# A change to a kernel

A Trainium2 kernel in Tile. Each change is traced through the code before it is run; then its result is given, and at the end why.

## The inputs

From the reference program:

~~~python
D_MODEL = 1024
BATCH = 1
SEQ = 2048
DEPTH = 1
DEC_BATCH = 8
DEC_SEQ = 8
PAST_LEN = 4096
PAGE_SIZE = 128
HEAD_DIM = 64
ATT_HEADS = (D_MODEL // 2) // HEAD_DIM
ATT_KV_HEADS = ATT_HEADS // 4
ATT_GROUP = ATT_HEADS // ATT_KV_HEADS
WINDOW = 128
ATT_BLOCK = WINDOW
ROPE_THETA = 10000.0
GLA_HEADS = 4
GLA_DK = (D_MODEL // 4) // GLA_HEADS
GLA_DV = (D_MODEL // 2) // GLA_HEADS
GLA_RANK = 16
GLA_GATE_TEMP = 16.0
GLA_CHUNK = 16
D_FF = 4 * D_MODEL
ATT_WIDTH = ATT_HEADS * HEAD_DIM
KV_WIDTH = ATT_KV_HEADS * HEAD_DIM
GLA_KW = GLA_HEADS * GLA_DK
GLA_VW = GLA_HEADS * GLA_DV
MIX_WIDTH = ATT_WIDTH + GLA_VW
IN_WIDTH = ATT_WIDTH + 2 * KV_WIDTH + 2 * GLA_KW + 2 * GLA_VW + GLA_RANK
EPS = 1e-6
kernel_name = "hymba_swa_sink_gla_sandwich_step"
_drawn_inputs = setup_inputs
def setup_inputs(seed: int = 0) -> dict:
    key = jax.random.key(seed)
    ks = jax.random.split(key, 20)
    nrm = jax.random.normal
    f32 = jnp.float32
    return {
        "x_prompt": nrm(ks[0], (BATCH, SEQ, D_MODEL), f32),
        "x_sample": nrm(ks[1], (DEC_BATCH, DEC_SEQ, D_MODEL), f32),
        "cache_k": nrm(ks[2], (DEPTH, DEC_BATCH, WINDOW, ATT_KV_HEADS, HEAD_DIM), f32),
        "cache_v": nrm(ks[3], (DEPTH, DEC_BATCH, WINDOW, ATT_KV_HEADS, HEAD_DIM), f32),
        "state_gla": nrm(ks[4], (DEPTH, DEC_BATCH, GLA_HEADS, GLA_DK, GLA_DV), f32),
        "w_in": nrm(ks[5], (DEPTH, D_MODEL, IN_WIDTH), f32) * D_MODEL ** -0.5,
        "w_gk2": nrm(ks[6], (DEPTH, GLA_RANK, GLA_KW), f32) * GLA_RANK ** -0.5,
        "b_gk": 0.02 * nrm(ks[7], (DEPTH, GLA_KW), f32),
        "g_gla": 1.0 + 0.05 * nrm(ks[8], (DEPTH, GLA_DV), f32),
        "sinks": 0.5 * nrm(ks[9], (DEPTH, ATT_HEADS), f32),
        "w_out": nrm(ks[10], (DEPTH, MIX_WIDTH, D_MODEL), f32) * MIX_WIDTH ** -0.5,
        "g_mix_pre": 1.0 + 0.05 * nrm(ks[11], (DEPTH, D_MODEL), f32),
        "g_mix_post": 1.0 + 0.05 * nrm(ks[12], (DEPTH, D_MODEL), f32),
        "g_ffn_pre": 1.0 + 0.05 * nrm(ks[13], (DEPTH, D_MODEL), f32),
        "g_ffn_post": 1.0 + 0.05 * nrm(ks[14], (DEPTH, D_MODEL), f32),
        "w_up": nrm(ks[15], (DEPTH, D_MODEL, D_FF), f32) * D_MODEL ** -0.5,
        "w_down": nrm(ks[16], (DEPTH, D_FF, D_MODEL), f32) * D_FF ** -0.5,
    }
def setup_inputs(seed=0):
    import zlib
    import numpy as np
    out = dict(_drawn_inputs(seed))
    spreads = {}
    factors = {'b_gk': 6.329, 'sinks': 8.0}
    for name, (base, spread) in spreads.items():
        noise = np.random.default_rng([zlib.crc32(name.encode()), seed]).standard_normal(out[name].shape)
        drawn = base * np.exp(spread * noise) if base else spread * noise
        out[name] = jnp.asarray(drawn.astype(out[name].dtype))
    for name, factor in factors.items():
        out[name] = (out[name] * factor).astype(out[name].dtype)
    return out
~~~

## The kernel

This version passes the check below. Parts that the changes do not touch are left out, as marked.

~~~python
from collections import deque
from contextlib import ExitStack
from itertools import chain, cycle, islice
import numpy as np
import concourse.bass as bass
import concourse.tile as tile
from concourse import mybir
from concourse.masks import make_identity
from concourse._compat import with_exitstack
F32 = mybir.dt.float32
F32R = mybir.dt.float32r
U8 = mybir.dt.uint8
# ... lines 13 to 17 left out
P = 128
D = 1024
KT = D // P
T = 2048
NB = T // P
# ... lines 23 to 25 left out
HD = 64
# ... lines 27 to 30 left out
NTILE = NB + 1
A_W = 768
A_N = 384
G_W = 1552
# ... lines 35 to 50 left out
G_EARLY, G_LATE = (3, 0), (1, 2)
# ... lines 52 to 58 left out
G_ORDER = (3, 0, 1, 2)
# ... lines 60 to 62 left out
B_ORDER = (*(j + b for j in range(4) for b in (0, 4)), NB, *(j + b for j in range(4) for b in (8, 12)))
def _level_tables(n, seg, levels):
    p = np.arange(n)
    k, t = p[:, None], p[None, :]
    same = (k // seg) == (t // seg)
    cols, masks = [], []
    for b in levels:
        start = t // (2 * b) * (2 * b)
        right = (t % (2 * b)) >= b
        cols.append(np.where(right, (k >= start + b) & (k <= t), (k > t) & (k < start + b)))
        mask = ((k // (2 * b)) == (t // (2 * b))) & ((k % (2 * b)) < b)
        masks.append(mask[:, right[0]])
    cols.append(same & (k <= t))
# ... lines 76 to 91 left out
    _, suf, msk = _level_tables(P, P, LEVELS)
# ... lines 93 to 112 left out
def f32(ap):
    return ap.bitcast(F32)
class InOrder:
    def __init__(self, tc, engine):
        self.tc, self.engine, self.last = tc, engine, None
    def __getattr__(self, name):
        call = getattr(self.engine, name)
        def queued(*a, **k):
            ins = call(*a, **k)
            if self.last is not None:
                how = mybir.DependencyInfo(mybir.DependencyClass.NoSync, mybir.DependencyReason.DATA)
                self.tc.add_manual_dep(ins.ins, self.last, how, reason="in order")
            self.last = ins.ins.name
            return ins
        return queued
@with_exitstack
def hybrid_step_kernel(ctx: ExitStack, tc: tile.TileContext, I, O):
# ... lines 130 to 138 left out
    nc.scalar.preload_act_table_set("natural_log_exp_and_others")
    def rows(i):
        return min(P, NTOK - i * P)
    def x_rows(i):
        return xp[i * P : (i + 1) * P, :] if i < NB else xs
    def y_rows(i):
        return yp[i * P : (i + 1) * P, :] if i < NB else ys
    te, ac, dv = (InOrder(tc, engine) for engine in (nc.tensor, nc.scalar, nc.vector))
    def open_pool(name, side="left"):
# ... lines 148 to 154 stand in the diff
    ps = ctx.enter_context(tc.tile_pool(name="ps", bufs=1, space=PSUM))
    cpool = ctx.enter_context(tc.tile_pool(name="cpool", bufs=1))
    dpool = ctx.enter_context(tc.tile_pool(name="dpool", bufs=1, space=DRAM))
    mix_d = [dpool.tile([P, KT, rows(i)], F32, name=f"mix_d{i}") for i in range(NTILE)]
    xt_d = [dpool.tile([P, 2, KT, rows(i)], F32, name=f"xt_d{i}") for i in range(NTILE)]
    h_d = [dpool.tile([P, 7, KT // 2, BT], F32, name=f"h_d{sb}") for sb in range(NSB)]
    s_d = [[dpool.tile([P, 7, BT], F32, name=f"s_d{sb}_{fc}") for fc in range(NFC)] for sb in range(NSB)]
    t_d = [dpool.tile([P, 4, 512], F32, name=f"t_d{fc}") for fc in range(NFC)]
    sm_d = dpool.tile([P, NFC, 2, 2 * NS], F32, name="sm_d")
    new_d = {name: dpool.tile([NS, P], F32, name=f"new_{name}") for name in "kv"}
    x1_d = [dpool.tile([rows(i), D], F32, name=f"x1_d{i}") for i in range(NTILE)]
# ... lines 166 to 179 left out
    def folded(out, p_, scalar=nc.scalar, vector=nc.vector):
        scalar.activation(out, p_[NS:], AF.Copy)
        vector.tensor_tensor(out, out, p_[:NS], op=ALU.add)
        return out
    def split_copy(hi, lo, src, vector=nc.vector):
        nc.scalar.activation(hi, src, AF.Copy)
        vector.tensor_tensor(lo, src, f32(hi), op=ALU.subtract)
    def split_gained(wh, wl, raw, k):
        g = gcol[:, k : k + 1]
        ac.activation(wh, raw, AF.Copy, scale=g)
        dv.scalar_tensor_tensor(wl, raw, g, f32(wh), op0=ALU.mult, op1=ALU.subtract)
    def load_raw(stg, k, c0, n, name, tag="w_raw", bufs=2):
        raw = stg.tile([P, n], F32, tag=tag, name=f"{name}_raw{k}", bufs=bufs)
        nc.sync.dma_start(raw, w_in[k * P : (k + 1) * P, c0 : c0 + n])
        return raw
    def three(ps, lh, ll, rh, rl, first, last, engine=nc.tensor):
        engine.matmul(ps, lh, rh, start=first, stop=False)
        engine.matmul(ps, lh, rl, start=False, stop=False)
        engine.matmul(ps, ll, rh, start=False, stop=last)
# ... lines 199 to 204 left out
    def open_gw(chunks):
        p_ = open_pool(f"g_w{chunks[0]}", "right")
        for c in chunks:
            gw[c] = (p_, *(p_.tile([P, KT, G_PAD[c]], F32R, tag=f"w{c}{u}", name=f"wg{c}_{u}") for u in range(2)))
        return p_
    def load_gw(c, k, *stage):
        return c, k, load_raw(sp, k, A_W + G_AT[c], g_width(c), f"wg{c}", *stage)
    def split_gw(c, k, raw):
        hi, lo = (t[:, k, : g_width(c)] for t in gw[c][1:])
        if c in G_LATE:
            split_gained(hi, lo, raw, k)
            return
        nc.gpsimd.tensor_tensor(raw, raw, gcol[:, k : k + 1].to_broadcast([P, g_width(c)]), op=ALU.mult)
        ac.activation(hi, raw, AF.Copy)
        nc.gpsimd.tensor_tensor(lo, raw, f32(hi), op=ALU.subtract)
# ... lines 220 to 234 left out
    def load_x(i):
        xs_in[i] = x = sp.tile([P, D], F32, tag="x", name=f"x_{i}", bufs=2)
# ... lines 237 to 241 left out
    def x_half(i, h, kind="d"):
# ... lines 243 to 245 left out
        kk = slice(h * 4, h * 4 + 4)
# ... lines 247 to 249 left out
        hi, lo = (t[:, kk, :n] for t in xTs[i])
        return (
            lambda: ac.activation(hi, pt[:, :, :n], AF.Copy),
            lambda: dv.tensor_tensor(lo, pt[:, :, :n], f32(hi), op=ALU.subtract),
        )
    def x_norm(i):
        n = rows(i)
        for u in range(2):
            stores.append((xt_d[i][:, u], f32(xTs[i][u][:, :, :n])))
        junk = sp.tile([P, D], mybir.dt.bfloat16, tag="kc", name=f"junk_{i}", bufs=1)
        ssq = sp.tile([P, 1], F32, tag="ssq", name=f"ssq_{i}", bufs=2)
        ac.activation(junk[:n], xs_in[i][:n], AF.Square, accum_out=ssq[:n])
        return lambda: rsqrt_mean(sp, rstd_all[:n, i : i + 1], ssq[:n], n, D, vector=dv)
# ... lines 263 to 266 left out
    def project(i, c, kind="a", wide=0):
        n = rows(i)
        xh, xl = xTs[i]
        p_ = bank([P, 512], kind, f"proj_{i}_{c}")
        proj[i, c] = p_
        cc = slice(c * A_N, (c + 1) * A_N)
        order = [(k, u) for u in range(3) for k in range(wide)] + [(k, u) for k in range(wide, KT) for u in range(3)]
        for k, u in order:
            x, w = ((xh, wh), (xh, wl), (xl, wh))[u]
            te.matmul(
                p_[:n, :A_N], x[:, k, :n], w[:, k, cc], start=k + u == 0, stop=k == KT - 1 and u == 2
# ... lines 278 to 281 left out
    def take_first(i):
        n = rows(i)
        qks[i] = sp.tile([P, 10, HD], F32, tag="qk", name=f"qk_{i}", bufs=2)
        scaled(qks[i].rearrange("p h d -> p (h d)")[:n, :A_N], i, proj.pop((i, 0))[:n, :A_N])
    def take_rest(i):
        n = rows(i)
        p_ = proj.pop((i, 1))
        w = 640 - A_N
        scaled(qks[i].rearrange("p h d -> p (h d)")[:n, A_N:640], i, p_[:n, :w])
        vps = p_[:n, w:A_N]
# ... lines 292 to 299 left out
        if i == NB - 1:
            vo = sp.tile([P, P], F32, tag="kc", name="vo", bufs=1)
            scaled(vo, i, p_[:n, w:A_N])
            stores.append((O["v_win_prompt"][0, 0].rearrange("w h d -> w (h d)"), vo))
        rs = rstd_all[:n, i : i + 1]
        return lambda: dv.scalar_tensor_tensor(vl, vps, rs, f32(vh), op0=ALU.mult, op1=ALU.subtract)
    def rotate(i, engine=nc.gpsimd):
        n = rows(i)
        qk, rope = qks.pop(i), ropes.pop(i)
# ... lines 309 to 328 left out
    half_of = slice(HD), slice(HD, P)
    def heads_T(i):
        n, rot = rows(i), rots.pop(i)
        if i == NB - 1:
            stores.append((O["k_win_prompt"][0, 0].rearrange("w h d -> w (h d)"), rot[:, 4].rearrange("p r d -> p (r d)")))
        if i == NB:
            for name, new in (("k", rot[:, 4].rearrange("p r d -> p (r d)")), ("v", vals[i])):
                stores.append((new_d[name], new[:NS]))
# ... lines 337 to 349 left out
        ks = sp.tile([P, 2, 2, P], F32R, tag="kh", name=f"kh_{i}", bufs=2)
        kl = sp.tile([P, 2, 2, P], F32R, tag="kl", name=f"kl_{i}", bufs=2)
        ac.activation(qs[0][half_of[0]], pq[half_of[0]], AF.Copy, scale=-0.125)
        for r in range(2):
            ac.activation(ks[half_of[r], r, 1, :], pk[half_of[r]], AF.Copy)
            if i > 0:
                nc.gpsimd.tensor_copy(ks[half_of[1 - r], r, 1, :], f32(ks[half_of[r], r, 1, :]))
            else:
                ac.activation(ks[half_of[1 - r], r, 1, :], pk[half_of[r]], AF.Copy)
        if i > 0:
            nc.gpsimd.tensor_copy(ks[:, :, 0, :], f32(heads[i - 1][1][:, :, 1, :]))
            nc.gpsimd.tensor_copy(kl[:, :, 0, :], f32(heads[i - 1][2][:, :, 1, :]))
        heads[i] = qs, ks, kl
        def lo(r):
            dv.tensor_tensor(kl[half_of[r], r, 1, :], pk[half_of[r]], f32(ks[half_of[r], r, 1, :]), op=ALU.subtract)
# ... lines 365 to 368 left out
        return {
            "lo0": lambda: lo(0),
            "hi1": lambda: ac.activation(qs[1][half_of[1]], pq[half_of[1]], AF.Copy, scale=-0.125),
            "lo1": lambda: lo(1),
        }
    def unit(i, r, jj, mo):
# ... lines 375 to 382 left out
        qs, ks, kl = heads[i]
        kh, kl = (t[:, r].rearrange("p a k -> p (a k)")[:, 2 * P - nk :] for t in (ks, kl))
# ... lines 385 to 421 left out
        both, hi, lo = ([v[:, r, u] for v in vs] for u in (slice(2), 0, 1))
        both = [v.rearrange("p u d -> p (u d)") for v in both]
        out = mo[rr, jj * 2 : jj * 2 + 2].rearrange("p j q -> p (j q)")
        if nkt == 1:
            te.matmul(av[:HD], hi[0], ph[:, 0], start=True, stop=False)
            te.matmul(av[:HD], hi[0], pl[:, 0], start=False, stop=False)
            te.matmul(av[:HD], lo[0], ph[:, 0], start=False, stop=True)
            yield
            ac.activation(out, av[:HD], AF.Copy)
        else:
            te.matmul(av, both[0], ph[:, 0], start=True, stop=False)
            for kt in range(2):
                te.matmul(av[:HD], hi[kt], pl[:, kt], start=False, stop=False)
# ... lines 435 to 440 left out
        if (r, jj) == (1, 1):
            stores.append((mix_d[i][:, 0:4, :], mo))
        yield
    def sample_unit(c, r, cached, kcs, mo):
        yield
        qs, kns = heads[NB]
        rr = slice(r * HD, (r + 1) * HD)
# ... lines 448 to 456 left out
        for b4 in range(4):
            b = c * 4 + b4
            lq = qs[rr, b].rearrange("p j t -> p (j t)")
            o_ = slice(b4 * 32, b4 * 32 + 32)
# ... lines 461 to 489 left out
        for b4 in range(4):
            o_ = slice(b4 * 32, b4 * 32 + 32)
# ... lines 492 to 497 left out
        if (c, r) == (1, 1):
            stores.append((mix_d[NB][:, 0:4, :], mo))
# ... lines 500 to 506 left out
    def projecting(i, xT, chunks, act=nc.scalar):
        n = rows(i)
        for c in chunks:
            p_ = bank([P, 512], "a", f"gproj_{i}_{c}")
            _, wh, wl = gw[c]
            products = ((xT[1], wh), (xT[1], wl)) if i == NB else ((xT[0], wh), (xT[0], wl), (xT[1], wh))
            for k in range(KT):
                for u, (x, w) in enumerate(products):
                    te.matmul(
                        p_[:, : g_width(c)], x[:, k, :], w[:, k, : g_width(c)],
# ... lines 517 to 529 left out
    def load_consts():
        raw = [gp_pool.tile([P, G_W], F32, tag="gp", name=f"c_raw{u}", bufs=2) for u in range(2)]
# ... lines 532 to 535 left out
        at = [0]
# ... lines 537 to 558 left out
    def run(products, n=None):
        deque(products if n is None else islice(products, n), 0)
    def start():
        nonlocal sink
        raws = {}
        def raw(c, k):
            tag, bufs = stages[(c * KT + k) % len(stages)]
            raws[c, k] = load_raw(sp, k, c * A_N, A_N, f"wa{c}", tag, bufs)
        def split(c, k):
            cc = slice(c * A_N, (c + 1) * A_N)
# ... lines 569 to 637 left out
        te.matmul(pj, sel, sinkj, start=True, stop=True)
        ac.activation(sinkp, pj, AF.Copy)
        run(fill, A_LEAD)
    def split_some(n):
        for _ in range(min(n, len(weights))):
            c, k, raw, stage = weights.popleft()
# ... lines 644 to 646 left out
    early, late = (deque((c, k) for c in cs for k in range(KT)) for cs in (G_EARLY, G_LATE))
# ... lines 648 to 666 left out
    for i in range(NB):
# ... lines 668 to 699 left out
        for u in range(4):
# ... lines 701 to 704 left out
            later = next(queue)
            next(later)
            run(fill, A_FILL[u][0])
            next(behind, None)
            next(behind, None)
            run(fill, A_FILL[u][1])
            if u < 2 and new:
                hi, todo[f"x{u}"] = x_half(i + 3, u)
                hi()
            elif u == 2:
                todo.update(heads_T(i + 1))
            do(u, "X")
            run(fill, A_FILL[u][2])
# ... lines 718 to 725 left out
            behind, now, ahead = now, ahead, later
# ... lines 727 to 729 left out
    fill = chain(fill, *(projecting(t, gxTs[t], G_LATE, ac) for t in G_FIRST))
    for n in range(4):
        later = next(queue, None)
# ... lines 733 to 736 left out
        run(fill, 10)
# ... lines 738 to 742 left out
        if later:
            next(later)
        run(fill, 13)
# ... lines 746 to 751 left out
        behind, now, ahead = now, ahead, later
    next(behind)
    run(fill, 8)
    run(behind)
    store()
    run(fill)
# ... lines 758 to 776 left out
    befores, afters = places("before", [P, 2, P]), places("after", [P, 2, P])
    qks = places("qk", [P, 2, 2, P], 2)
    zts, lhs, lls = places("zt", [P, 256], 2), places("lh", [P, 256], 2, F32R), places("ll", [P, 256], 2, F32R)
    def x_place(name, shape=(P, KT, P), kind=F32R):
        return [sp.tile(list(shape), kind, tag=f"gx{u}", name=f"gx{u}_{name}", bufs=2) for u in range(2)]
    x_first = x_place(G_NEXT[0])
# ... lines 783 to 809 left out
        for _ in range(S_WAIT[0] if i == NB else 1):
# ... lines 811 to 847 left out
    def leveled(xk, xq, dec, qk, l, b, n):
        dl, dr = halves(dec[:, :, l, :], b)
        if xk is not None:
            nc.vector.tensor_tensor(halves(xk[:, :, l, :n], b)[0], dl, halves(qk[:, :, 0, :], b)[0], op=ALU.mult)
        qr = halves(qk[:, :, 1, :], b)[1]
        for r in range(2):
            rr = slice(r * HD, (r + 1) * HD)
# ... lines 855 to 857 left out
    def level_sums(before, after, dec, l, b):
        left, right = halves(dec[:, :, l, :], b)
        (bl, br), al = halves(before, b), halves(after, b)[0]
# ... lines 861 to 878 left out
    def finish_out(i, og_src, sg, n, kind):
# ... lines 880 to 891 left out
        for _ in range(S_WAIT[1] if i == NB else 1):
# ... lines 893 to 896 left out
        if i == NB - 1:
            hi, lo = late_mix
            nc.vector.tensor_copy(hi, pt)
            nc.vector.tensor_tensor(lo, pt, f32(hi), op=ALU.subtract)
        else:
            mo = next(mos)
            nc.scalar.activation(mo[:, :, :n], pt[:, :, :n], AF.Copy)
            nc.sync.dma_start(mix_d[i][:, 4:8, :], mo[:, :, :n])
    def decayed(i, gp):
        assert (i, 3) in projected
        parts = yield from decays(i, gp, P)
# ... lines 908 to 911 left out
        before, after = next(befores), next(afters)
        nc.vector.tensor_copy(before, tT)
        nc.gpsimd.memset(after, 0.0)
        pre[i] = *parts[1:], before, after
    def gla(i, gp, og=iter(())):
        assert {(i, 0), (i, 1)} <= projected
        lh, ll, before, after = pre.pop(i)
# ... lines 919 to 922 left out
        deque(og, 0)
        kd = next(kds)
        e_ = bank([P, 256], "d", f"es_{i}")
        te.matmul(e_, suf, lh, start=True, stop=False)
        te.matmul(e_, suf, ll, start=False, stop=True)
        ex = nc.scalar.activation(kd, e_, AF.Exp, scale=1.0 / 16)
        nc.gpsimd.tensor_tensor(kd, kd, gp[:, 256:512], op=ALU.mult)
        with tc.issue_after(ex.ins):
            sg = gate(i, gp, P)
        at = AT
        put_diagonal(i, at, gp, P)
        for l, b in enumerate(LEVELS):
            level_sums(before, after, dec, l, b)
            leveled(XK if l else None, XQ, dec, qk, l, b, P)
        yield G_FILL[1], 2
        following = decayed(i + 1, gps[i + 1]) if i < NB - 1 else iter(())
# ... lines 939 to 942 left out
        for l0 in range(0, NL, 2):
# ... lines 944 to 946 left out
            for l in range(l0, min(l0 + 2, NL)):
                for g in range(2):
                    hh = slice(2 * g, 2 * g + 2)
# ... lines 950 to 953 left out
                    for u, uu in enumerate(half_of):
# ... lines 955 to 966 left out
            for l in range(l0, min(l0 + 2, NL)):
                if l == NL - 1:
                    for g in range(2):
                        hh = slice(2 * g, 2 * g + 2)
                        nc.scalar.activation(at[:HD, hh, HD:], gm[half_of[g], l - l0, hh], AF.Copy)
                    continue
                for u, uu in enumerate(half_of):
                    put_level(at[uu, :, uu], gm[uu, l - l0, :, u * 32 : u * 32 + 32], msk[uu, l, u * 32 : u * 32 + 32], LEVELS[l], HD)
        So, Sn = S[i % 2], S[(i + 1) % 2]
        for g in range(2):
            for r in range(2):
                rr, cc = slice(r * HD, (r + 1) * HD), slice(r * P, (r + 1) * P)
                nc.vector.scalar_tensor_tensor(
                    Sn[rr, g, cc], So[rr, g, cc], dec[rr, g, NL, P - 1 : P], ds[rr, g],
# ... lines 981 to 984 left out
        for g in range(2):
            hh = slice(2 * g, 2 * g + 2)
# ... lines 987 to 992 left out
        ogs_of[i] = og = finish_out(i, lambda h: o_[:, h, :], sg, P, "e")
        if i == NB - 1:
            yield from og
# ... lines 996 to 1000 left out
    def gla_sample(gp):
# ... lines 1002 to 1006 left out
        _, lh, ll = yield from decays(i, gp, NS, "b")
# ... lines 1008 to 1022 left out
        for l, b in enumerate(S_LEVELS):
            leveled(s_xk, s_xq, s_dec, qk, l, b, NS)
        for r in range(2):
            rr = slice(r * HD, (r + 1) * HD)
# ... lines 1027 to 1033 left out
        for l, b in enumerate(S_LEVELS):
# ... lines 1035 to 1041 left out
        for g in range(2):
            oe = bank([P, 2, NS], "b", f"s_oe{g}")
            for b in range(DB):
                bb = slice(b * DT, (b + 1) * DT)
# ... lines 1046 to 1049 left out
            for b2 in range(DB // 2):
# ... lines 1051 to 1055 left out
                for u in range(2):
                    for r, rr in enumerate(half_of):
                        h = 2 * g + r
                        te.matmul(ds[rr, u], s_kx[:, u, rr], gv[:, h * P : (h + 1) * P], start=True, stop=True)
                dst = s0[:, b2 * 2 : b2 * 2 + 2, :]
                nc.vector.tensor_tensor(dst, dst, ds, op=ALU.add)
            nc.sync.dma_start(O["gla_sample"][0, :, 2 * g : 2 * g + 2].rearrange("b h k v -> (h k) b v"), s0)
            if g == 0:
                nc.sync.dma_start(s0, state[1])
                for _ in range(S_WAIT[2]):
                    yield
        yield
        ob = bank([P, 4, P], "b", "s_ob")
# ... lines 1069 to 1076 stand in the diff
        nc.sync.dma_start(f32(m[:, 0, :ks, :n]), mix_d[i][:, :ks])
        if i == NB:
            split_copy(m[:, 1, :, :NS], m[:, 1, :, NS:], f32(m[:, 0, :, :NS]))
            return m[:, 1], None
        split_copy(m[:, 1, :ks, :n], m[:, 2, :ks, :n], f32(m[:, 0, :ks, :n]))
        parts = [[m[:, u, k, :n] for k in range(ks)] for u in (1, 2)]
        if i == NB - 1:
# ... lines 1084 to 1093 stand in the diff
                    products = [(mh[:, k], w) for w in wo[k]]
                else:
                    products = (mh[k], wo[k][0]), (mh[k], wo[k][1]), (ml[k], wo[k][0])
                for u, (x, w) in enumerate(products):
                    te.matmul(p_, x, w[:, cc], start=k + u == 0, stop=k == KT - 1 and u == len(products) - 1)
                    yield
            banks.append(p_)
    def out_proj(i):
        banks = []
        for _ in out_projecting(nc.tensor, i, banks):
            pass
        return banks
    def load_wo(ks, c):
        parts = [gw[c][0].tile([P, 3, D], F32R, tag=f"w{c}{u}", name=f"wo{u}_{c}") for u in range(2)]
        if len(ks) == 2:
            late_mix.extend(t[:, 2, :512].rearrange("p (h t) -> p h t", h=4) for t in parts)
        for n, k in enumerate(ks):
            wo[k] = [t[:, n, :] for t in parts]
            raw = raws[k % 4]
            if k < 4:
                for r in range(2):
                    e0 = r * 256 + k * HD
                    nc.sync.dma_start(raw[r * HD : (r + 1) * HD], w_out[e0 : e0 + HD, :])
            else:
                nc.sync.dma_start(raw, w_out[k * P : (k + 1) * P, :])
            split_copy(*wo[k], raw)
            yield
    def products():
        xT = {G_NEXT[0]: load_T(G_NEXT[0], x_first)}
# ... lines 1123 to 1129 stand in the diff
                        next(loads, None)
# ... lines 1131 to 1150 stand in the diff
    side = iter(())
    gps[NB] = gp_s
    for i in range(NB):
        parts = [gla(i, gps[i], ogs_of.pop(i - 1, iter(())))]
        if i == 0:
            parts = [(n or (12, True) for n in decayed(i, gps[i])), *parts]
        for n, free in chain.from_iterable(parts):
            deque(islice(fill, n // 2), 0)
            for _ in range(free):
                next(side, None)
            deque(islice(fill, n - n // 2), 0)
        if i == 0:
            side = gla_sample(gp_s[:NS])
    deque(fill, 0)
# ... lines 1165 to 1169 left out
    H = {}
    def h_place(sb, p):
        H[p] = [h_pools[p].tile([P, KT // 2, BT], F32R, tag=f"h{p}{u}", name=f"H{p}{u}_{sb}", bufs=1) for u in range(2)]
    def open_pools(to, names, label, side="left"):
        to.update({name: open_pool(f"{label}_{name}", side) for name in names})
    def close_pools(pools, names=None):
        for name in list(pools)[::-1] if names is None else names[::-1]:
            pools.pop(name).release()
# ... lines 1178 to 1180 left out
    open_pools(U, ("raw", "xs", "ah", "al", "bh", "bl", "st1", "t"), "u")
# ... lines 1182 to 1190 left out
    gpost, gpre = (t_place(u, [P, D], name) for u, name in enumerate(("gpost", "gpre")))
    for t, name in ((gpost, "g_mix_post"), (gpre, "g_ffn_pre")):
        nc.sync.dma_start(t, I[name][0].partition_broadcast(P))
    def load_x(i, sync=nc.sync):
        if i == B_ORDER[-1]:
            x = s_first[:, 4:6].rearrange("p a t -> p (a t)")
            return x, sync.dma_start(x, x_rows(i))
        x = R["x"].tile([P, D], F32, tag="x", name=f"bx_{i}", bufs=2)
        return x, sync.dma_start(x[: rows(i)], x_rows(i))
# ... lines 1200 to 1207 stand in the diff
        at, pair = B_ORDER.index(i), i in B_ORDER[-2:]
        x = res_x.pop(i, None) or load_x(i)[0]
        ssq = ends[at % 2]
        if i == B_ORDER[-1]:
            x1 = s_second[:, 4:6].rearrange("p a t -> p (a t)")
        else:
            x1 = hs_pool.tile([P, D], F32, tag=f"h{at % 2}", name=f"x1_{i}", bufs=1)
        if i == NB:
            banks = [folded(x1[:NS, c * 512 : (c + 1) * 512], p_) for c, p_ in enumerate(banks)]
# ... lines 1217 to 1219 left out
        for c in range(2):
            cc = slice(c * 512, (c + 1) * 512)
            scalar.activation(junk[:n, cc], banks[c][:n], AF.Square, accum_out=ssq[:n, c : c + 1])
        vector.tensor_tensor(ssq[:n, 0:1], ssq[:n, 0:1], ssq[:n, 1:2], op=ALU.add)
        rs = ssq[:, 3:5]
        rsqrt_mean(edge, rs[:n, 0:1], ssq[:n, 0:1], n, D, vector=vector)
        yield
        for c in range(2):
            cc = slice(c * 512, (c + 1) * 512)
            vector.scalar_tensor_tensor(
                x1[:n, cc], banks[c][:n], rs[:n, 0:1], gpost[:n, cc], op0=ALU.mult, op1=ALU.mult
# ... lines 1231 to 1235 left out
        rsqrt_mean(edge, rs[:n, 1:2], ssq[:n, 2:3], n, D, vector=vector)
# ... lines 1237 to 1240 left out
        q = slice(j * P, (j + 1) * P)
        if pair:
            sums[i] = t_place(0, [P, 2, BT], "ht_last") if second else s_second[:, 2:4]
        elif i < NB and not second and i:
            sums_place(sb, j)
        for h in range(2):
            kk = slice(h * 4, h * 4 + 4)
            if kinds is None:
                pt = next_bank("cdce", f"xnT_{i}_{h}")
            else:
                pt = bank([P, 512], kinds[h], f"xnT_{i}_{h}")
# ... lines 1252 to 1254 left out
            if i == NB:
                split_copy(xsT[:, kk, :NS], xsT[:, kk, NS:], pt[:, :, :NS], vector)
                continue
            if pair:
# ... lines 1259 to 1262 left out
            if sb == 0 and not second:
                split_copy(H[h + 1][0][:, :, q], H[h + 1][1][:, :, q], pt, vector)
        if pair:
            part = slice(2, 3) if second else slice(0, 2)
# ... lines 1267 to 1269 left out
        if pair and second:
            (a0, a1), (a6, a2) = ([sums[u][:, h] for h in range(2)] for u in B_ORDER[-2:])
# ... lines 1272 to 1278 left out
        if i == NB or not second or pair:
# ... lines 1280 to 1282 left out
        kept = slice(2 * (sb == 0), 7)
        sync.dma_start(h_d[sb][:, kept, :, q], ht[:, kept])
    h_raws = {}
    def fetch_h(sb, p, staged=False):
# ... lines 1287 to 1291 left out
        for u, raw in enumerate(h_raws[p]):
            sy.dma_start(raw, h_d[sb][:, p - 1, 2 * u : 2 * u + 2])
    def split_h(p, staged=None):
        if staged is not None:
            h_place(staged, p)
        for u, raw in enumerate(h_raws.pop(p)):
            split_by(ac, dv, *(t[:, 2 * u : 2 * u + 2] for t in H[p]), raw)
    raws, halves_ = {}, {}
    def load_up(g):
# ... lines 1301 to 1303 left out
        raws[g] = [
            (hs_pool if other else U["raw"]).tile(
                [P, KT // 2, FC], F32, tag=f"{'h' if other else 'raw'}{c}", name=f"raw{c}_{g}", bufs=1
# ... lines 1307 to 1309 left out
        for c, raw in enumerate(raws[g]):
            sy.dma_start(raw, src[:, 4 * c : 4 * c + 4])
    def split_by(scalar, vector, hi, lo, src):
        scalar.activation(hi, src, AF.Copy)
        vector.tensor_tensor(lo, src, f32(hi), op=ALU.subtract)
    def split_up(g, which, scalar=ac, vector=dv):
# ... lines 1316 to 1319 left out
        split_by(scalar, vector, *parts, raws[g][which][:, :, :w])
    def quarters(g):
        return [[raw[:, :, u * P : (u + 1) * P] for u in range(2)] for raw in raws[g]]
# ... lines 1323 to 1325 left out
        dv.tensor_tensor(t[:, :, 0], a21, a22, op=ALU.add)
        dv.tensor_tensor(t[:, :, 1], a11, a21, op=ALU.subtract)
    def sums_24(g):
        (a11, a21), (a12, a22) = quarters(g)
        t = sums[g]
        dv.tensor_tensor(t[:, :, 0], t[:, :, 0], a11, op=ALU.subtract)
        dv.tensor_tensor(t[:, :, 1], a12, t[:, :, 0], op=ALU.subtract)
    def split_sums(g, n):
        halves_[g, n] = parts = [
# ... lines 1335 to 1343 stand in the diff
            split_up(0, 1, nc.scalar, nc.vector)
            (a11, a21), (a12, a22) = quarters(0)
            halves_[0, 13] = [
                U[f"s13{u}"].tile([P, KT // 2, 2, P], F32R, tag="s", name=f"s13{u}_0", bufs=1) for u in "hl"
            ]
            nc.vector.tensor_tensor(a22, a21, a22, op=ALU.add)
            nc.vector.tensor_tensor(a21, a11, a21, op=ALU.subtract)
            for n_, src in enumerate((a22, a21)):
                split_by(nc.scalar, nc.vector, *(t[:, :, n_] for t in halves_[0, 13]), src)
            nc.vector.tensor_tensor(a22, a22, a11, op=ALU.subtract)
            nc.vector.tensor_tensor(a12, a12, a22, op=ALU.subtract)
    res = residual(*early.pop(0), sync=sy)
    run(res, 5)
    mh, ml = mixes.pop(B_ORDER[-1], None) or load_mix(B_ORDER[-1])
    last_banks = [next_bank("aabb", f"out_{B_ORDER[-1]}_{c}") for c in range(2)]
    for k in range(KT):
        for c in range(2):
            for u, (x, w) in enumerate(((mh[k], wo[k][0]), (mh[k], wo[k][1]), (ml[k], wo[k][0]))):
                te.matmul(
                    last_banks[c], x, w[:, c * 512 : (c + 1) * 512], start=k + u == 0, stop=k == KT - 1 and u == 2,
                    skip_group_check=True,
                )
    for p_ in w_pools[::-1]:
        p_.release()
# ... lines 1368 to 1372 left out
    run(res)
    res_11 = residual(*early.pop(0), ac, dv, te, sy)
    run(res_11, 3)
    fetch_h(0, 6)
    s_first, s_second = (U[f"st{u}"].tile([P, 7, BT], F32, tag="st", name=f"st_{u}", bufs=1) for u in range(2))
    res_x[B_ORDER[-1]] = load_x(B_ORDER[-1], sy)[0]
# ... lines 1379 to 1381 left out
    run(res_11, 1)
# ... lines 1383 to 1386 left out
    res = residual(B_ORDER[-1], last_banks, ac, dv, te, sy, "ec")
    def weight(g, p, u, k):
# ... lines 1389 to 1392 left out
        return t[:, k, (slice(P), slice(P, FC), slice(FC))[cols]]
    t_raws, first_sums = {}, sum(g < NFC for g, _ in SUM_AT)
    def load_down(k):
        fc, half = divmod(k, 2)
        t_raws[k] = t = t_place(half, [P, 2, 2, FC], f"t_{k}")
        cols = slice(half * FC, (half + 1) * FC)
# ... lines 1399 to 1401 left out
    def sum_down(g, at):
        if (g, at) not in SUM_AT:
# ... lines 1404 to 1406 left out
        t = t_raws.pop(k).rearrange("p u c d -> p (u c) d")
# ... lines 1408 to 1412 left out
    def squared(t, src=None):
        ac.activation(t, t if src is None else src, AF.Relu)
        ac.activation(t, t, AF.Square)
    kept = []
    def up(g, before):
# ... lines 1418 to 1420 left out
        X, Z, Y, V = (bank([P, BT], kind, f"u{kind}_{g}") for kind in ("ab"[first], "c", "ba"[first], "de"[g % 2]))
        sam = bank([P, BT], "b", f"sam_{fc}") if sb == 0 else None
        for p in UP_FIRST if first else UP_ORDER:
            if 0 < p < 8:
                out = {1: X, 2: X, 5: Z, 3: Z, 7: V, 4: V, 6: Y}[p]
                hi, lo = H[p]
                for k in range(KT // 2):
                    for u, (a, b) in enumerate(((0, hi), (0, lo), (1, hi))):
                        te.matmul(
                            out, weight(g, p, a, k), b[:, k], start=p in (1, 5, 7, 6) and k + u == 0,
                            stop=k == KT // 2 - 1 and u == 2, skip_group_check=True,
# ... lines 1432 to 1434 left out
            elif sb == 0 and p < 9:
                sample_up(fc, p // 8, sam)
            if p == 1:
# ... lines 1438 to 1443 left out
                if g != NFC:
                    deque(before, 0)
# ... lines 1446 to 1449 left out
                elif more:
                    sums_13(g + 1)
                if g == 1:
                    run(res)
# ... lines 1454 to 1458 left out
            elif p == 5:
                if g % NFC != 1:
                    ac.activation(s[:, 3], Z, AF.Copy)
                if first:
                    run(res, 1)
                    split_h(3)
            elif p == 7:
# ... lines 1466 to 1471 left out
                if first:
                    run(res, 1)
                elif more:
                    split_sums(g + 1, 13)
            elif p == 0 and first:
                run(res_11)
                load_up(1)
                run(res, 1)
            elif p == 0 and more:
                split_up(g + 1, 0)
            elif p == 6:
# ... lines 1483 to 1487 left out
                elif more:
                    sums_24(g + 1)
            elif p == 3:
# ... lines 1491 to 1494 left out
                if first:
                    split_up(1, 0)
                    run(res, 1)
            elif p == 8 and sb == 0:
                both = U["sam"].tile([P, FC], F32, tag="sam", name=f"both_{fc}", bufs=1)
                ac.activation(both, sam[:, :FC], AF.Copy)
                if first:
                    run(res, 1)
            elif p == 2:
                squared(s[:, 0], X)
                if first:
# ... lines 1506 to 1509 left out
                    for n, src in enumerate((a22, a12)):
# ... lines 1511 to 1513 left out
            elif p == 9 and sb == 0:
# ... lines 1515 to 1520 left out
        if first:
            sums_13(1)
            split_sums(1, 13)
            run(res, 1)
            sums_24(1)
            split_sums(1, 24)
        if g == NFC:
            deque(before, 0)
# ... lines 1529 to 1540 left out
        def end():
# ... lines 1542 to 1549 left out
            else:
                kept.append(s)
        return end()
    def sample_up(fc, c, sam):
        for k in range(KT // 2):
            for u in range(2):
                te.matmul(
                    sam[:, :FC], xsT[:, 4 * c + k, :], weight(fc, 8 * c, u, k), start=c + k + u == 0,
                    stop=c == 1 and k == KT // 2 - 1 and u == 1, skip_group_check=True,
# ... lines 1559 to 1568 left out
    def down_place(n, which):
        home, tag = ((("raw", "raw0"), ("xs", "x"), ("h", "h1"), ("bh", "w")), (("raw", "raw1"), ("h", "h0"), ("ah", "w"), ("bl", "w")))[which][n % 4]
# ... lines 1571 to 1573 left out
    def down_fetch(n):
# ... lines 1575 to 1578 left out
        raw_parts[n] = [f32(lo) for hi, lo in parts[n]]
# ... lines 1580 to 1587 left out
    def down_split(n, scalar=ac, vector=dv):
        if n < len(units):
            for (hi, lo), raw in zip(parts[n], raw_parts.pop(n)):
                split_by(scalar, vector, hi, lo, raw)
    end = iter(())
# ... lines 1593 to 1595 left out
    deque(end, 0)
    close_pools(U, ["t", "s13h", "s13l", "sam", "t13", "s24h", "s24l"])
    close_pools(U, ["st0"])
    for p in H_LATE[::-1]:
        h_pools.pop(p).release()
# ... lines 1601 to 1607 left out
    def squares(i, src, dd, out):
        junk = Dp["j"].tile([P, D], mybir.dt.bfloat16, tag="junk", name=f"fjunk_{i}_{dd.start}", bufs=1)
        ac.activation(junk[: rows(i), dd], src, AF.Square, accum_out=out)
    one, two = slice(0, 512), slice(512, D)
    x1s = {}
    def load_x1(i):
        if i >= 12 and i < NB:
            x1s[i] = Dp["lx"].tile([P, D], F32, tag=f"lx{i % 4}", name=f"lx1_{i}", bufs=1)
        else:
            x1s[i] = Dp["x1"].tile([P, D], F32, tag="x1", name=f"fx1_{i}", bufs=6)
        sy.dma_start(x1s[i][: rows(i)], x1_d[i])
    def finish(i, fi):
        n = rows(i)
        ssq = Dp["n"].tile([P, 1], F32, tag="fssq", name=f"fssq_{i}", bufs=2)
        squares(i, fi[:n], slice(0, D), ssq[:n])
        rs = Dp["n"].tile([P, 1], F32, tag="frs", name=f"frs_{i}", bufs=2)
        rsqrt_mean(Dp["n"], rs[:n], ssq[:n], n, D, vector=dv)
# ... lines 1625 to 1627 left out
        add(fi[:n], fi[:n], x1s.pop(i)[:n])
# ... lines 1629 to 1631 left out
    def prepare_last(i, j, fi):
        x1 = x1s.pop(i)
        ssq = Dp["n"].tile([P, 4], F32, tag="lssq", name=f"lssq_{i}", bufs=4)
        squares(i, fi[:, two], two, ssq[:, 1:2])
        fg = Dp["fa"].tile([P, D], F32, tag=f"f{j}", name=f"lfg_{i}", bufs=1)
        dv.tensor_tensor(fg[:, two], fi[:, two], gpost[:, two], op=ALU.mult)
        dv.tensor_scalar(ssq[:, 2:3], ssq[:, 1:2], 1.0 / D, EPS, op0=ALU.mult, op1=ALU.add)
        ending[i] = x1, fg, ssq
        yield
    def finish_last(i, fi):
# ... lines 1642 to 1644 left out
        ac.activation(ssq[:, 3:4], ssq[:, 0:1], AF.Ln, scale=1.0 / D, bias=ssq[:, 2:3])
# ... lines 1646 to 1653 left out
    def gather(sb, p, j, f, p_):
        a, b = sb * 8 + j, sb * 8 + 4 + j
        for i, at, home in ((a, 1, "fa"), (b, 6, "fb")):
            if p == at:
                f[i] = Dp[home].tile([P, D], F32, tag=f"f{j}", name=f"f_{i}", bufs=1)
        fa, fb = f.get(a), f[b]
        if p == 6:
            ac.activation(fb[:, two], p_, AF.Copy)
            yield 0.1
        elif p == 1:
            add(fb[:, two], fb[:, two], p_)
            ac.activation(fa[:, one], p_, AF.Copy)
            yield 0.7
        elif p == 5:
            add(fa[:, two], fb[:, two], p_)
            yield 0.7
        elif p == 7:
            add(fb[:, one], fb[:, two], p_)
            yield 0.7
            add(fb[:, two], fa[:, two], p_)
            yield 0.7
        elif p == 2:
            add(fa[:, one], fa[:, one], p_)
            yield 0.7
        elif p == 3:
            add(fa[:, two], fa[:, two], p_)
            yield 0.7
        else:
            add(fb[:, one], fb[:, one], p_)
            yield 0.7
    def gather_sample(p, f, p_):
        if p == 1:
            f[NB] = Dp["fs"].tile([P, D], F32, name="fs")
            for cc in (one, two):
                ac.activation(f[NB][:, cc], p_, AF.Copy)
        else:
            cc = one if p == 2 else two
            add(f[NB][:, cc], f[NB][:, cc], p_)
        yield 0.7
        if p == 3:
            fs = Dp["fs"].tile([NS, D], F32, name="fs_fold")
# ... lines 1695 to 1697 left out
    f, todo, slow, late = {}, deque(), deque(), DOWN_ORDER[-1]
# ... lines 1699 to 1701 left out
    def down_products(n, j):
        sb, p, fc = units[n]
        (sh, sl), (th, tl) = parts[n]
        q = slice(j * P, (j + 1) * P)
        three(banks[j], sh[:, q], sl[:, q], th, tl, fc == 0, fc == NFC - 1, te)
    for n, (sb, p, fc) in enumerate(units):
        if fc == 0:
            banks = [down_bank(f"dn_{sb}_{p}_{j}") for j in range(4)]
# ... lines 1710 to 1758 left out
        for _ in range(1 + (sb == 1 and p == late)):
# ... lines 1760 to 1779 left out
def kernel(**inputs):
# ... lines 1781 to 1783 left out
    arrays, ins, outs = {}, {}, {}
    given = {name: np.ascontiguousarray(inputs[name]) for name in _INS}
    for name, a in {**given, **_constants()}.items():
        arrays[f"in_{name}"] = a
        ins[name] = nc.dram_tensor(f"in_{name}", a.shape, mybir.dt.from_np(a.dtype), kind="ExternalInput").ap()
    for name, shape in _OUTS:
        outs[name] = nc.dram_tensor(f"out_{name}", shape, F32, kind="ExternalOutput").ap()
# ... lines 1791 to 1794 left out
~~~

## The check

Each version is built for the chip and then run in the instruction-level simulator with its race detector on. The run must end, and the outputs must be finite and agree with the reference within bounds. A version can fail by a data race, a semaphore race, a deadlock, NaN or inf, wrong values, a read of memory that it has not written, or a refusal by the build. The simulator fills memory that was never written with NaN and refuses most reads of bytes that still belong to an earlier tile. Tile gives a tile its slot at its first write; tiles of one tag take their slots in the order in which the code first writes them, while other ready work may be reordered; a deadlock over slots is found when the kernel is built.

## Change 1, to the kernel above

~~~diff
--- before.py
+++ after.py
@@ -148,7 +148,7 @@
         return tc.alloc_tile_pool(name=name, bufs=1, side=side, reuse_waits="tile")
     def bank(shape, kind, name):
         return ps.tile(shape, F32, tag=kind, name=name, bufs=1 if kind in "de" else 2)
-    turns = {"aabb": 0, "cdce": 0}
+    turns = {"aabb": 2, "cdce": 0, "cc": 0}
     def next_bank(kinds, name):
         turns[kinds] += 1
         return bank([P, 512], kinds[(turns[kinds] - 1) % len(kinds)], name)
@@ -1069,8 +1069,16 @@
         for h in range(4):
             te.transpose(ob[:NS, h, :], s_oT[:, h, :], ident)
         yield from finish_out(i, lambda h: ob[:NS, h, :], sg, NS, "b")
-    def load_mix(i):
+    def first_mixes():
+        for i in B_ORDER[:2]:
+            mixes[i] = load_mix(i)
+            yield
+    def load_mix(i, lo=None, hi=None):
         n = rows(i)
+        if lo is not None:
+            nc.sync.dma_start(f32(lo), mix_d[i])
+            split_copy(hi, lo, f32(lo))
+            return [[t[:, k, :] for k in range(KT)] for t in (hi, lo)]
         p_, c = gw[G_ORDER[0]][0], G_ORDER[0]
         m = p_.tile([P, 3, KT, P], F32R, tag=f"w{c}{(B_ORDER.index(i) + 1) % 2}", name=f"mt_{i}")
         ks = KT // 2 if i == NB - 1 else KT
@@ -1084,10 +1092,10 @@
             for t, late in zip(parts, late_mix):
                 t.extend(late[:, h, :] for h in range(4))
         return parts
-    def out_projecting(te, i, banks):
+    def out_projecting(te, i, banks, kinds="aabb"):
         mh, ml = mixes.pop(i, None) or load_mix(i)
         for c in range(2):
-            p_ = next_bank("aabb", f"out_{i}_{c}")
+            p_ = next_bank(kinds, f"out_{i}_{c}")
             cc = slice(c * 512, (c + 1) * 512)
             for k in range(KT):
                 if i == NB:
@@ -1123,7 +1131,7 @@
         for i, after in zip(G_NEXT, (*G_NEXT[1:], None)):
             if after is not None:
                 xT[after] = load_T(after, x_place(after))
-            loads = iter(())
+            loads, later = iter(()), iter(())
             for c, ks in zip(G_ORDER, WO_PARTS):
                 for n, _ in enumerate(projecting(i, xT[i], (c,))):
                     if n % 8 == 4:
@@ -1131,20 +1139,36 @@
                     yield
                 if after is None:
                     deque(loads, 0)
-                    if not raws:
+                    if c == G_ORDER[0]:
                         raws.extend(x_place("raw", (P, D), F32))
                         raws.extend((s0_place.rearrange("p b v -> p (b v)"), gp_s[:, :D]))
-                    loads = load_wo(ks, c)
-                    if c == G_ORDER[1]:
-                        mixes.update((j, load_mix(j)) for j in B_ORDER[:2])
+                        loads = first_mixes()
+                    elif c == G_ORDER[1]:
+                        loads = load_wo(ks, c)
+                    else:
+                        later = chain(later, load_wo(ks, c))
         deque(loads, 0)
         deque(side, 0)
-        for i, after in zip(B_ORDER, B_ORDER[2:4]):
-            banks = []
-            early.append((i, banks))
-            yield from out_projecting(te, i, banks)
-            if i == B_ORDER[0]:
-                mixes[after] = load_mix(after)
+        pair, third = B_ORDER[:2], B_ORDER[2]
+        pairs = [(mixes.pop(i), [next_bank("aabb", f"out_{i}_{c}") for c in range(2)]) for i in pair]
+        early.extend((i, banks) for i, (_, banks) in zip(pair, pairs))
+        for k in range(KT):
+            for (mh, ml), banks in pairs:
+                if k < 5 and banks is pairs[0][1]:
+                    next(later)
+                elif k == 5 and banks is pairs[0][1]:
+                    mixes[third] = load_mix(third, *x_place("mt"))
+                for c, p_ in enumerate(banks):
+                    cc = slice(c * 512, (c + 1) * 512)
+                    for u, (x, w) in enumerate(((mh[k], wo[k][0]), (mh[k], wo[k][1]), (ml[k], wo[k][0]))):
+                        te.matmul(
+                            p_, x, w[:, cc], start=k + u == 0, stop=k == KT - 1 and u == 2, skip_group_check=True
+                        )
+                        yield
+        mixes[B_ORDER[3]] = load_mix(B_ORDER[3])
+        banks = []
+        early.append((third, banks))
+        yield from out_projecting(te, third, banks, "cc")
     wo, pre, ogs_of, mixes, raws, late_mix = {}, {}, {}, {}, [], []
     early = []
     fill = products()
@@ -1200,8 +1224,6 @@
     res_x = {}
     for i in B_ORDER[:2]:
         res_x[i], loaded = load_x(i)
-    with tc.issue_after(loaded.ins):
-        mixes[B_ORDER[3]] = load_mix(B_ORDER[3])
     sy = InOrder(tc, nc.sync)
     def residual(i, banks, scalar=nc.scalar, vector=nc.vector, tensor=nc.tensor, sync=nc.sync, kinds=None):
         n = rows(i)
@@ -1335,9 +1357,10 @@
             U[f"s{n}{'hl'[u]}"].tile([P, KT // 2, 2, P], F32R, tag="s", name=f"s{n}{u}_{g}", bufs=1) for u in range(2)
         ]
         split_by(ac, dv, *parts, sums[g])
-    for n, i in enumerate(B_ORDER[2:-1]):
+    run(residual(*early.pop(0), kinds="de"))
+    for n, i in enumerate(B_ORDER[3:-1], 1):
         early.append((i, out_proj(i)))
-        run(residual(*early.pop(0)))
+        run(residual(*early.pop(0), kinds="de" if n == 1 else None))
         if n == len(B_ORDER) - 5:
             load_up(0)
             split_up(0, 0, nc.scalar, nc.vector)
~~~

### Trace

1. The hunks, in order.
 - `turns`: "aabb" starts at 2, and a new key "cc" selects the two "c" PSUM banks.
 - `first_mixes` is added. `load_mix(i, lo, hi)` can fill two given [128,8,128] F32R tiles. `out_projecting` takes `kinds`.
 - `products`: the mixes load lazily after chunk 3. `load_wo` for chunks 1 and 2 moves into `later`. Tiles 0 and 4 are projected interleaved by k. Tile 1 gets tag "gx0"/"gx1" places and banks "cc". The tile 5 mix loads here.
 - The issue_after load of the tile 5 mix is removed.
 - The residual loop starts at `B_ORDER[3:-1]`, n from 1, with one residual before it. The first two residuals use "de".

2. Order values. `B_ORDER` is 0,4,1,5,2,6,3,7,16,8,12,9,13,10,14,11,15, so the pair is (0,4), the third is 1 and the fourth is 5.

3. Who writes `mixes[0]` and `mixes[4]` before `mixes.pop(i)`? `loads = first_mixes()` is set after chunk 3 of the last tile. It is advanced while chunk 0 is projected and finished by `deque(loads, 0)`. Their tags are w31 and w30, whose weights were last read by chunk 3 of that tile. The slots therefore come free. Any early read of `mix_d[0]` or `mix_d[4]` concerns tiles far behind the last projected one, and those stores are traced already.

4. `wo` before use. `load_wo` for chunk 0 is drained at the end of chunk 1. `later` then gets five `next` calls, at k = 0..4. `WO_PARTS` is not printed. The old code asked for a mix and a wo part in the same w3 tags, which fits only if the first part is empty. Eight entries over the other three slots of [P,3,D], with one part of length 2 holding `late_mix`, give sizes 3,3,2. If chunk 0 holds k=0..2, `later` yields five times and wo[3] arrives at k=0, wo[7] at k=4. Each is traced before its read. The exact order is unseen.

5. Staging in `raws`. Indices 2 and 3 are `s0_place` and `gp_s`, which the sample unit uses. Chunk 0's part is issued at the same point as before. The others now follow `deque(side, 0)`, so they are safer.

6. `x_place("mt")` at k==5. Tags gx0/gx1 have two slots each: the last xT and the raw tile. The last xT is fully read by the end of chunk 2, so "mt" takes its slot. Size is 8*128*4 = 4096 bytes, the same as the others. The DMA writes `f32(lo)`, the scalar copy makes `hi`, and the subtract rewrites `lo` in place elementwise. `(hi, lo)` is returned, matching `mh, ml`. Multiplying hi*wh, hi*wl, lo*wh is right.

7. Tile 5's mix has index 3, tag w30, the slot of tile 4's mix. It is loaded after the pair's last matmul is traced. Tile 2 (index 4) takes w31, freed by tile 0. Both pools live until `w_pools` is released.

8. Interleaved accumulation: can one group's start clear another's bits? Each [P,512] F32 tile fills one 2 KiB bank, and the four groups lie in four banks. The Trainium skill's PSUM page limits the clear to the output's own bank, so the groups stay separate. `start` occurs once per bank, at k=0,u=0.

9. Bank rotation. With turns at 2, tile 0 gets b,b and tile 4 gets a,a; turns reach 6. Tile 1 holds c,c. All of a, b, c are then held, leaving d and e.
 - residual(0) with "de" needs no c and frees b,b.
 - n=1: tile 5 gets b,b; residual(4) with "de" frees a,a.
 - n=2: tile 2 gets a,a; residual(1) takes "cdce", starting at c. Does it wait on itself? Its own banks are last read in the `scalar_tensor_tensor` into x1, before the transposes, so c is released.
 - n=3: tile 6 wants b,b while tile 5 holds them, and residual(5) is traced after. `out_proj` uses plain `nc.tensor`, and residual(5)'s scalar and vector reads do not depend on tile 6, so they run as ready work and free the banks.
 - n=13: tile 11. Turns are 6+26 = 32, so `last_banks` get a,a. The old count was 4+28 = 32, the same. "cdce" is at 22 here against 28 before, if each residual takes two: 11 residuals, n=3..13, plus residual(1) make 12, hence 24. This corrects the 22. Both 24 and 28 are 0 mod 4.

10. Early list length: 3, minus one before the loop, then 13 appends and 13 pops, leaves 2. The old one was 2+14-14 = 2. n==12 still falls on tile 14, so `load_up(0)` and the first `split_up` keep their place.

11. Do a, b, c held within the fill starve gla(15)? Printed gla lines use "d" and "e"; projecting uses "a" and is over; the sample uses "b" and is drained. Old code also held a,a and b,b here. The bank kind at the omitted level lines may be "c". Tile 1 takes "c" only after the pair's 96 yields; what is left of the fill is run by `deque(fill, 0)` after gla(15). `G_FILL` is unprinted, so no collision is shown.

12. `late_mix` must be filled before `hi, lo = late_mix` in tile 15's finish. With the 2-part last, that happens at k=3, after 36 pair yields. The finish stands at the end of gla(15). Whether the fill reaches it depends on the same unseen budget.

13. Removed ordering: `issue_after(loaded.ins)` only steered issue. The tile 5 load still follows the stores to `mix_d[5]` through tracked accesses. U pools opened over the gx places wait by tile for the third's matmuls, which need only c banks.

14. Weighing. No printed line gives a fault. The riskiest new access is the pair of c banks held by tile 1. Bank kinds "de" for the first two residuals and the reads before residual(1)'s transposes close it there. The remaining doubt is a slot deadlock or an empty `late_mix` at build time from the unseen fill counts. A pass is the forecast.

Verdict before the run: it passes the check (chance of passing: 80 in 100).

### Result

The version passed the check. It also gave the right result on a Trainium2 chip.

## Why change 1 passed

A near version deadlocked:

~~~text
DeadlockException: Deadlock detected!
Tile ub_0_11074 (needed by I-11079, InstMatmult from kernel.py::121) is waiting for a slot of tag 'b' of pool 'ps' (bufs=2); all of that tag's slots are held by out_15_0_10939, out_15_1_10940.
If the tiles on a line above must be live at the same time, raise bufs= for their tag or give some of them another tag.
  line 1817, in kernel: with tile.TileContext(nc) as tc:
~~~

From that version to this one:

~~~diff
--- before.py
+++ after.py
@@ -149,5 +149,5 @@
     def bank(shape, kind, name):
         return ps.tile(shape, F32, tag=kind, name=name, bufs=1 if kind in "de" else 2)
-    turns = {"aabb": 0, "cdce": 0, "cc": 0}
+    turns = {"aabb": 2, "cdce": 0, "cc": 0}
     def next_bank(kinds, name):
         turns[kinds] += 1
@@ -1077,5 +1077,4 @@
         n = rows(i)
         if lo is not None:
-            lo, hi = (t.rearrange("p (k t) -> p k t", k=KT) for t in (lo, hi))
             nc.sync.dma_start(f32(lo), mix_d[i])
             split_copy(hi, lo, f32(lo))
@@ -1142,6 +1141,5 @@
                     deque(loads, 0)
                     if c == G_ORDER[0]:
-                        spare.extend(x_place("raw", (P, D)))
-                        raws.extend(f32(t) for t in spare)
+                        raws.extend(x_place("raw", (P, D), F32))
                         raws.extend((s0_place.rearrange("p b v -> p (b v)"), gp_s[:, :D]))
                         loads = first_mixes()
@@ -1155,11 +1153,10 @@
         pairs = [(mixes.pop(i), [next_bank("aabb", f"out_{i}_{c}") for c in range(2)]) for i in pair]
         early.extend((i, banks) for i, (_, banks) in zip(pair, pairs))
-        deque(later, 0)
         for k in range(KT):
             for (mh, ml), banks in pairs:
-                if 0:
-                    pass
+                if k < 5 and banks is pairs[0][1]:
+                    next(later)
                 elif k == 5 and banks is pairs[0][1]:
-                    mixes[third] = load_mix(third, *spare)
+                    mixes[third] = load_mix(third, *x_place("mt"))
                 for c, p_ in enumerate(banks):
                     cc = slice(c * 512, (c + 1) * 512)
@@ -1173,5 +1170,5 @@
         early.append((third, banks))
         yield from out_projecting(te, third, banks, "cc")
-    wo, pre, ogs_of, mixes, raws, late_mix, spare = {}, {}, {}, {}, [], [], []
+    wo, pre, ogs_of, mixes, raws, late_mix = {}, {}, {}, {}, [], []
     early = []
     fill = products()
~~~

The tightest place is the kind of banks that tile 15's `last_banks` get. Tile 1 now draws from `"cc"`, so `"aabb"` gets two fewer calls before them: 4 for the pair and 26 for the 13 tiles of `B_ORDER[3:-1]`, against 4 + 28 before the change. Starting at 2, the count is 2 + 4 + 26 = 32, and 32 mod 4 = 0 gives a,a, as in the passing kernel.

That matters because the first `up` takes X from `"ab"[first]`, which is "b". The message shows a matmul that needs X (`ub_0`) waiting for its slot; `UP_FIRST`, which sets how early X comes, is not printed. `sam` takes a "b" bank too. The other "ab" bank, Y, comes from `"ba"[first]`, which is "a", and by then the `run(res, …)` calls may have freed the a banks.

The near version has `"aabb": 0`: 30 mod 4 = 2, so tile 15 gets b,b. Its message says so: `ub_0` waits for tag 'b', held by `out_15_0` and `out_15_1`. Their readers in `residual(B_ORDER[-1], last_banks, ac, dv, te, sy, "ec")` are advanced inside `up`, on in-order queues. Likely those reads stand behind work that needs X; the message does not name the closing edge. The deciding rule is the code's rotation plus `bufs=2`, where the held banks' readers stand in order behind work that needs X; the message confirms the tag and its holders. The near version's other differing hunks do not touch bank kinds.

The trace in hindsight. Step 9 decided it: it computed 2 + 4 + 26 = 32 and a,a for `last_banks`. It closed that only with "the same" as the old count and never tied it to X in `up`, which is the real constraint; step 14 then named another place, the c banks, as the riskiest. One false number stands in step 9, `"cdce" is at 22 here`; it is 24 (n=2..13 make 12 residuals of two), and the step itself corrects it. The other counts hold: 96 and 36 yields, 13 appends and pops, tile 14 at n=12, tags w31 and w30.

Steps 4, 11, 12 and 13 rested on left-out lines: `WO_PARTS`, `G_FILL`, the level banks, pool placement. The pass settles their doubts about slots and an empty `late_mix` for the build.

To carry over. When a change adds or removes calls on a rotating PSUM bank counter, recount which kind the last long-held banks get, and compare it with the kind that the next phase's first product takes.
